# A change to a kernel

A Trainium2 kernel in raw Bass. Each change is traced through the code before it is run; then its result is given, and at the end why.

## The inputs

From the reference program:

~~~python
D_MODEL = 1024
BATCH = 1
SEQ = 256
DEPTH = 2
REL_BUCKETS = 32
REL_MAX_EXACT = 16
REL_MAX_DIST = 128
ATTN_HEADS = 8
GLA_HEADS = 4
GLA_DK = 64
GLA_DV = 128
GLA_RANK = 16
GLA_TAU = 16.0
GLA_CHUNK = 64
SWA_HEADS = ATTN_HEADS
SWA_KV_HEADS = 2
SWA_DH = 64
SWA_WINDOW = 128
MOBA_HEADS = ATTN_HEADS
MOBA_KV_HEADS = 2
MOBA_DH = 128
MOBA_BLOCK = 256
MOBA_TOPK = 3
MOBA_Q_CHUNK = 32
EPS = 1e-6
A_WIDTH = GLA_HEADS * GLA_DV
B_WIDTH = SWA_HEADS * SWA_DH
C_WIDTH = MOBA_HEADS * MOBA_DH
EVEN_WIDTH = A_WIDTH + B_WIDTH
EVEN_SPLITS = (GLA_HEADS * GLA_DK, GLA_HEADS * GLA_DK, A_WIDTH, GLA_RANK, A_WIDTH,
               B_WIDTH, SWA_KV_HEADS * SWA_DH, SWA_KV_HEADS * SWA_DH, B_WIDTH)
EVEN_COLS = 2832
ODD_SPLITS = (C_WIDTH, MOBA_KV_HEADS * MOBA_DH, MOBA_KV_HEADS * MOBA_DH, C_WIDTH)
ODD_COLS = 2560
N_EVEN = (DEPTH + 1) // 2
N_ODD = DEPTH // 2
PLE_DIM = 256
N_EVEN_2 = (DEPTH + 1) // 2
N_ODD_2 = DEPTH // 2
DA_HEADS = 4
DA_HEAD_DIM = 64
ROPE_THETA = 500000.0
def setup_inputs(seed=0):
    out = dict(first_inputs(seed))
    for name, value in second_inputs(seed + 1).items():
        if name != "x":
            out[name + "_2"] = value
    for name, value in third_inputs(seed + 2).items():
        if name != "x":
            out[name + "_3"] = value
    return out
def setup_inputs(seed=0):
    import zlib
    import numpy as np
    out = dict(_drawn_inputs(seed))
    spreads = {}
    factors = {'c_ln_b_2': 2.748,
     'attn_norm_g_3': 2.7,
     'mla_q_norm_g_3': 8.0,
     'mla_kv_norm_g_3': 8.0,
     'ffn_norm_g_3': 4.087,
     'final_norm_g_3': 2.979}
    for name, (base, spread) in spreads.items():
        noise = np.random.default_rng([zlib.crc32(name.encode()), seed]).standard_normal(out[name].shape)
        drawn = base * np.exp(spread * noise) if base else spread * noise
        out[name] = jnp.asarray(drawn.astype(out[name].dtype))
    for name, factor in factors.items():
        out[name] = (out[name] * factor).astype(out[name].dtype)
    return out
~~~

## The kernel

This version passes the check below. Parts that the changes do not touch are left out, as marked.

~~~python
import concourse.bass as bass
from concourse import mybir
F32 = mybir.dt.float32
F32R = mybir.dt.float32r
I32 = mybir.dt.int32
U32 = mybir.dt.uint32
ALU = mybir.AluOpType
ACT = mybir.ActivationFunctionType
AX_X = mybir.AxisListType.X
ENG = mybir.EngineType
ds = bass.ds
P = 128
# ... lines 13 to 15 left out
NT = SEQ // P
META = 16
KEYS3 = META + SEQ
# ... lines 19 to 33 left out
THREE = (P, P, META)
# ... lines 35 to 45 left out
    at, table = 0, {}
# ... lines 47 to 50 left out
CONSTS, N_CONST = layout(
    ("ident", P), ("tri", P), ("same", P), ("half", 2), ("tril", P), ("causal", P + SEQ),
    ("causal3", P + META + KEYS3), ("cos16", 48), ("sin16", 48), ("cos32", 96), ("sin32", 96), ("experts", NEXP),
# ... lines 54 to 70 left out
    def tell(self, ins, sem):
        ins.then_inc(sem, 1)
        self.sent[sem.num] = self.sent.get(sem.num, 0) + 1
    def told(self, sem):
        return sem, self.sent[sem.num]
    def next(self, sem, by=1):
        self.passed[sem.num] = self.passed.get(sem.num, 0) + by
        return sem, self.passed[sem.num]
# ... lines 79 to 97 left out
SIGNALS = (
# ... lines 99 to 102 left out
    "ke_made kept ki_copied ki_turned kr_copied kr_turned kv_added left line_stored logged masked masked_l "
    "meta_parts meta_turned mixed meta_cleared mla_roped normed ones_set pair_used out_stored outed p_loaded params parts_high parts_low "
    "plain pool_roped probs_turned placed prod prod_out qk_roped ranked rank_rows reduced relu_made root route_made routed router_loaded "
    "expert_stored zero_stored rows_stored0 rows_stored1 scale_spread scaled scored small_made small_out soft spatial_done spatial_loaded "
    "spread squared states sunk summed topped turned units_read var_made var_sq weighed wsn_ready x_first x_last "
    "xs_act xs_dve z_made z_scaled").split()
class Kernel:
    def __init__(self, nc, args, out):
# ... lines 111 to 116 left out
        self.consts = buf("consts", [P, N_CONST])
# ... lines 118 to 127 left out
        self.spread = nc.alloc_sbuf_tensor_at("spread", [P, NEXP, SEQ], F32R, offset=work_at + 4 * SPREAD)
# ... lines 129 to 131 left out
        self.small = buf("small", [P, 256])
        self.both_gains = self.small[:, 224:240]
        self.ps = nc.alloc_psum_tensor("ps", [P, 8, 512], F32)
# ... lines 135 to 144 left out
    def const(self, name, rows=P):
        at, width = CONSTS[name]
        return self.consts[0:rows, at:at + width]
    def col(self, name, k):
        return self.col_set(name)[:, k:k + 1]
    def col_set(self, name):
        at, width = COLS[name]
        return self.cols[:, at:at + width]
    def row(self, name):
        at, width = ROWS[name]
# ... lines 155 to 190 left out
def split_high(A, k, flow, c, i=0, halves=(0, 1)):
# ... lines 192 to 205 left out
def wait_split(T, flow, c, i=0):
# ... lines 207 to 211 left out
    T.e.matmul(out, x[0], w[0], start=start, stop=False, **more)
    T.e.matmul(out, x[0], w[1], start=False, stop=False, **more)
    return T.e.matmul(out, x[1], w[0], start=False, stop=stop, **more)
def split_high_next(A, k, c, halves=(0, 1)):
# ... lines 216 to 223 left out
def turn_pe(T, k, src, tiles, k_tiles, freed="parts_low", at=0):
    width = sum(tiles)
    banks = turn_banks(tiles, k_tiles)
    for b, ks in enumerate(banks):
        if b >= 4:
            T.e.wait_ge(*T.next(k.s[freed]))
        for n, kt in enumerate(ks):
            col = n * width
            for t, rows in enumerate(tiles):
                ins = T.e.transpose(k.ps[0:P, at + b % 4, col:col + rows], src(t, rows)[:, kt * P:(kt + 1) * P],
                                    k.const("ident", rows)[:, 0:rows])
                col += rows
        T.tell(ins, k.s["turned"])
    T.next(k.s[freed], min(4, len(banks)))
def gain_of(k, gain, kt):
    if gain in ("first", "third"):
        at = 8 * ("first", "third").index(gain) + kt
        return k.both_gains[:, at:at + 1]
    return 1.0 if gain is None else k.col(gain, kt)
def turn_act(A, k, tiles, k_tiles, high, gain=None, at=0, k0=0):
    width = sum(tiles)
    for b, ks in enumerate(turn_banks(tiles, k_tiles)):
        A.e.wait_ge(*A.next(k.s["turned"]))
        for n, kt in enumerate(ks):
            g = gain_of(k, gain, k0 + kt)
            ins = A.e.activation(high[:, kt, 0:width], k.ps[:, at + b % 4, n * width:(n + 1) * width], ACT.Copy,
# ... lines 250 to 288 left out
def turn_columns(T, k, b, t):
    for n in range(2):
        kt = 2 * b + n
        ins = T.e.transpose(k.ps[:, 4 + b, (n * NT + t) * P:(n * NT + t + 1) * P], k.h[:, t, kt * P:(kt + 1) * P],
                            k.const("ident"))
    return ins
def turn_pair(T, k, b, turned="turned"):
    turn_columns(T, k, b, 0)
    T.tell(turn_columns(T, k, b, 1), k.s[turned])
def turn_first(T, k, turned="turned"):
    turn_pair(T, k, 0, turned)
    turn_pair(T, k, 1, turned)
def turn_last(T, k, t, turned="turned"):
    for b in (2, 3):
        ins = turn_columns(T, k, b, t)
# ... lines 304 to 306 left out
    turn_dve(V, k, TWO, 4, k.xT, gain, at=4)
def turn_last_dve(V, k, gain):
    turn_dve(V, k, TWO, 4, tuple(part[:, 4:8, :] for part in k.xT), gain, at=6, k0=4)
def first_products(T, k, sem, bank):
    c = T.chunk
    high, low = k.xT
    parts = k.s["parts_low"]
    def products(t, kts):
        for kt in kts:
            x = (high[:, kt, t * P:(t + 1) * P], low[:, kt, t * P:(t + 1) * P])
            ins = times(T, k.ps[:, bank, t * CW:(t + 1) * CW], x, weights(k, c, kt * CW, CW), t == 0 and kt == 0,
                        kt == KT - 1, skip_group_check=True)
        return ins
    if sem is None:
# ... lines 321 to 328 stand in the diff
    T.e.wait_ge(k.main.split, 2 * c + 1)
    T.e.wait_ge(parts, T.passed[parts.num])
    products(0, range(4))
    if sem is not None:
        T.e.wait_ge(sem, T.passed[sem.num])
        turn_last(T, k, 1)
    products(1, range(4))
# ... lines 336 to 344 left out
def first_pairs_pe(T, k, tiles):
# ... lines 346 to 359 left out
    if len(tiles) > NT:
        T.e.wait_ge(*T.next(k.s["meta_parts"]))
        for kt in range(KT):
            x = (high[:, kt, SEQ:KEYS3], low[:, kt, SEQ:KEYS3])
            ins = times(T, k.ps[0:META, 2, 0:CW], x, weights(k, c, kt * CW, CW), kt == 0, kt == KT - 1)
# ... lines 365 to 369 left out
        ins = A.e.activation(k.work[:, SCR + t * 512:SCR + (t + 1) * 512], k.h[:, t, cols], ACT.Square,
                             accum_out=squares_of(k, 0)[:, 2 * half + t:2 * half + t + 1])
# ... lines 372 to 378 left out
        for t in range(NT):
            ins = A.e.activation(k.mix[:, t, :], gained_of(k)[:, t, :], ACT.Square,
                                 accum_out=squares_of(k, 1)[:, t:t + 1])
        A.tell(ins, k.s["squared"])
        root_act(A, k, first_scale_of(k))
    root_act(A, k, scale_of(k))
def deferred_act(A, k, gain, sem, first, last, twice=False, start=False):
# ... lines 386 to 392 stand in the diff
    turn_act(A, k, TWO, 4, k.xT[0][:, 4:8, :], gain, at=6, k0=4)
    if start:
        A.e.wait_ge(k.s["x_last"], 16)
    else:
        A.e.wait_ge(*A.next(sem, last))
    A.join()
    A.tell(square_act(A, k, 1), k.s["squared"])
# ... lines 400 to 421 left out
        ins = V.e.tensor_tensor(gained[:, t, :], k.h[:, t, :], k.wide[:, 0, :], ALU.mult)
# ... lines 423 to 441 left out
    at = WIDE_ROWS.index(name)
    A.e.dma_start(k.wide[:, 0, :], k.a["wide_rows"][:, at * D:(at + 1) * D].to_broadcast([P, D])).then_inc(
        k.s["final_loaded"], 16)
def meta_of(k):
    return k.work[0:META, 6144:6144 + D]
def meta_square_act(A, k):
    A.e.wait_ge(k.s["spatial_loaded"], 64)
    A.tell(A.e.activation(k.work[0:META, 6144 + D:6144 + 2 * D], meta_of(k), ACT.Square,
                          accum_out=k.small[0:META, 52:53]), k.s["squared"])
def meta_var_dve(V, k):
    V.e.wait_ge(*V.next(k.s["squared"]))
    V.tell(V.e.tensor_scalar(k.small[0:META, 53:54], k.small[0:META, 52:53], 1.0 / D, 1e-6, ALU.mult, ALU.add),
           k.s["var_made"])
def meta_root_act(A, k):
    A.e.wait_ge(*A.next(k.s["var_made"]))
    A.tell(A.e.activation(k.small[0:META, 54:55], k.small[0:META, 53:54], ACT.Sqrt), k.s["root"])
def meta_norm_dve(V, k):
    r = k.small[0:META, 54:55]
    newton(V, k, r, k.small[0:META, 53:54], k.small[0:META, 55:56])
    V.join()
    V.tell(V.e.tensor_scalar(meta_of(k), meta_of(k), r, None, ALU.mult), k.s["normed"])
def meta_pe(T, k):
    T.e.wait_ge(*T.next(k.s["normed"]))
    for kt in range(KT):
        ins = T.e.transpose(k.ps[:, 7, kt * META:(kt + 1) * META], meta_of(k)[:, kt * P:(kt + 1) * P],
                            k.const("ident", META)[:, 0:META])
    T.tell(ins, k.s["meta_turned"])
def meta_parts_dve(V, k):
    scaled_rows = k.work[:, 6144 + D:6144 + D + KT * META].rearrange("p (k m) -> p k m", k=KT)
    high, low = (part[:, :, SEQ:KEYS3] for part in k.xT)
    V.e.wait_ge(*V.next(k.s["meta_turned"]))
    V.step(V.e.tensor_tensor(scaled_rows, k.ps[:, 7, 0:KT * META].rearrange("p (k m) -> p k m", k=KT),
                             k.col_set("attn3").unsqueeze(2).to_broadcast([P, KT, META]), ALU.mult))
# ... lines 475 to 480 left out
class Round:
    def __init__(self, k, c0, u0, n, i=0):
# ... lines 483 to 488 left out
        self.bank, self.turned = k.ps[:, 4 + par, :], k.ps[:, 6 + par, 0:2 * P]
# ... lines 490 to 507 left out
def dense_pe(T, k, u):
# ... lines 509 to 559 left out
    for t in range(NT):
        ins = T.e.matmul(k.ps[:, 6, t * P:(t + 1) * P], k.const("tril")[:, P - 1:P].to_broadcast([P, P]),
# ... lines 562 to 581 left out
        T.tell(sums(1, t, 0, c, stop=True), k.s["ffn_made"])
    sums(0, 0, 1, c)
    T.tell(sums(1, 0, 1, c, stop=True), k.s["ffn_made"])
# ... lines 585 to 592 left out
def skip_split(A, k, flow, c, i=0):
# ... lines 594 to 628 left out
def dense_dve(V, k, u):
    flow, c0 = k.main, V.chunk
    places, sums, (high, low) = hidden_of(k)
    spread, diagonal = scale_rows(k)
# ... lines 633 to 643 left out
    for t in range(NT):
        ins = V.e.tensor_scalar(diagonal[:, t, :], k.const("ident"), scale_of(k)[:, t:t + 1], None, ALU.mult)
# ... lines 646 to 685 left out
def key_columns(dst, src):
    return ([(src(NT), META)] + [(src(t), P) for t in range(NT)], dst)
def stats(k):
    return tuple(k.small[:, at:at + 32].rearrange("p (h t) -> p h t", t=NT) for at in (64, 96, 128))
def attended(T, k):
    T.e.wait_ge(k.s["outed"], T.passed[k.s["outed"].num])
# ... lines 692 to 696 left out
class Jobs:
# ... lines 698 to 702 left out
    def pe(self, T, k, part):
        nb = len(self.banks)
        for n in part:
# ... lines 706 to 710 left out
            for src, rows in sources:
                width = src.shape[-1]
                ins = T.e.transpose(k.ps[0:width, self.banks[n % nb], at:at + P], src, k.const("ident"))
# ... lines 714 to 737 left out
class Steps:
    def __init__(self, heads, keys, q, kk, values, blocks, scale, bias, out, dv, score, prob, outs, meta=None,
                 sink=None, gate=None, paired=False):
        self.paired = paired
        self.heads, self.keys, self.q, self.kk, self.values, self.blocks = heads, keys, q, kk, values, blocks
        self.scale, self.bias, self.out, self.dv, self.sink, self.gate = scale, bias, out, dv, sink, gate
        self.score, self.prob, self.outs, self.meta = score, prob, outs, meta
        self.at, self.all = (0, keys[0]), sum(keys)
        self.one_bank = outs[0][0] == outs[1][0]
        self.pad = 0 if sink is None else 1
    def scores(self, k, h):
        return k.ps[:, self.score[h % len(self.score)], 0:self.all]
# ... lines 750 to 753 left out
    def row_of(self, k, h, t):
        if not self.pad:
            return self.logits_of(k, h, t)
        return self.padded(k, h)[:, self.at[t] + t:self.at[t] + t + self.keys[t] + 1]
    def sink_columns(self, k, h):
        return self.padded(k, h)[:, 0::self.all + 1]
    def logits_of(self, k, h, t):
        return self.logits(k, h)[:, self.at[t]:self.at[t] + self.keys[t]]
    def whole(self, t):
        return [col for col, rows in self.blocks if rows == P][:t + 1]
    def meta_rows(self, k):
        return k.ps[0:META, self.meta, 0:NT * P]
# ... lines 766 to 783 stand in the diff
        if h and a.one_bank:
            T.e.wait_ge(*T.next(k.s["outed"]))
        n = 0
        for t in range(NT):
            out = a.got(k, h)[:, t * a.dv:(t + 1) * a.dv]
            last = len(a.blocks) - NT + t
            for b in range(last + 1):
                if a.blocks[b][1] == P:
                    left, n = k.probT[:, h % 2, n, :], n + 1
                else:
# ... lines 794 to 799 stand in the diff
        T.e.wait_ge(*T.next(k.s["soft"]))
        if h >= 2 and not a.one_bank:
            T.e.wait_ge(*T.next(k.s["outed"]))
        n = 0
        for t in range(NT):
            for col in a.whole(t):
                ins = T.e.transpose(k.ps[:, bank, at + n * P:at + (n + 1) * P], a.logits_of(k, h, t)[:, col:col + P],
                                    ident)
                n += 1
# ... lines 809 to 814 stand in the diff
def exp_act(A, k, a, s):
    nmax, total, extra = stats(k)
    if s >= a.heads:
        return
    A.e.wait_ge(*A.next(k.s["topped"]))
    for t in range(NT):
        L = a.row_of(k, s, t)
        ins = A.e.activation(L, L, ACT.Exp, bias=nmax[:, s, t:t + 1], accum_out=total[:, s, t:t + 1])
    A.tell(ins, k.s["soft"])
def spread_act(A, k, a, s):
    h = s - 1
    if not 0 <= h < a.heads:
        return
    bank, at = a.prob[h % 2]
    A.e.wait_ge(*A.next(k.s["probs_turned"]))
    if h >= 2:
        A.e.wait_ge(*A.next(k.s["weighed"]))
    ins = A.e.copy(k.probT[:, h % 2, 0:3, :].rearrange("p b w -> p (b w)"), k.ps[:, bank, at:at + 3 * P])
    if a.meta:
        ins = A.e.copy(k.probM[0:META, h % 2, :, :].rearrange("p b w -> p (b w)"), a.meta_rows(k))
    A.tell(ins, k.s["spread"])
    if h == a.heads - 1:
        A.next(k.s["weighed"], 2)
def mask_dve(V, k, a, s):
    nmax, total, extra = stats(k)
    if s >= a.heads:
        return
    V.e.wait_ge(*V.next(k.s["scored"]))
    if s >= 2:
        V.e.wait_ge(*V.next(k.s["probs_turned"]))
    V.tell(V.e.scalar_tensor_tensor(a.logits(k, s), a.scores(k, s), a.scale, a.bias(s), ALU.mult, ALU.add),
           k.s["masked_l"])
    V.e.wait_ge(*V.told(k.s["masked_l"]))
# ... lines 848 to 850 left out
        ins = V.e.tensor_reduce(nmax[:, s, t:t + 1], a.row_of(k, s, t), AX_X, ALU.max, negate=True)
    V.tell(ins, k.s["topped"])
    if s == a.heads - 1:
        V.next(k.s["probs_turned"], 2)
def out_dve(V, k, a, s):
# ... lines 856 to 859 left out
    V.e.wait_ge(*V.next(k.s["soft"]))
# ... lines 861 to 865 left out
        ins = V.e.tensor_tensor(a.out(h), got, total[:, h, :].unsqueeze(2).to_broadcast([P, NT, a.dv]), ALU.mult)
# ... lines 867 to 870 left out
    V.tell(ins, k.s["outed"])
def sinks_pool(G, k):
    a = Even(k).swa(k)
    G.e.wait_ge(k.s["params"], 128)
    G.e.wait_ge(k.s["bias_made"], 1)
    for s in range(a.heads):
        if s >= 2:
            G.e.wait_ge(*G.next(k.s["soft"]))
        G.tell(G.e.tensor_copy(a.sink_columns(k, s), a.sink(s).to_broadcast([P, NT])), k.s["sunk"])
def set_up_sync(k):
    x = k.a["x"].rearrange("b (t p) d -> p (b t) d", p=P)
    k.nc.sync.dma_start(k.h[:, :, 0:512], x[:, :, 0:512]).then_inc(k.s["x_first"], 16)
    k.nc.sync.dma_start(k.h[:, :, 512:1024], x[:, :, 512:1024]).then_inc(k.s["x_last"], 16)
def set_up_act(A, k):
    a, s, e = k.a, k.s, Even(k)
# ... lines 886 to 893 stand in the diff
    A.e.dma_start(e.b_up, a["gla_b"].to_broadcast([P, 256])).then_inc(s["params"], 16)
# ... lines 895 to 904 stand in the diff
    V.tell(V.e.memset(k.small[0:33, 192:200], NEG), k.s["masked"])
    V.tell(V.e.memset(e.attT, 0.0), k.s["cleared"])
    V.e.wait_ge(k.s["x_first"], 48)
    V.e.tensor_tensor(k.both_gains[:, 0:8], k.col_set("final1"), k.col_set("mix0"), ALU.mult)
    V.step(V.e.tensor_tensor(k.both_gains[:, 8:16], k.col_set("final2"), k.col_set("attn3"), ALU.mult))
def bias_vectors_pe(T, k):
    bucket = k.logit[0:33, :, :, :].rearrange("p a t k -> p a (t k)")
    T.e.wait_ge(k.s["params"], 128)
    for kind in range(2):
        ins = T.e.matmul(k.ps[0:8, 6 + kind, 0:BIAS], k.small[0:33, 192:200], bucket[:, kind, 0:BIAS],
                         start=True, stop=True)
# ... lines 916 to 936 left out
def chunk_pe(T, k, m, tiles, after=None, within=None, bank=None):
# ... lines 938 to 940 left out
    if m >= 2:
        evac = T.next(k.s["evac"])
        if bank is None:
            T.e.wait_ge(*evac)
    for t, rows in enumerate(tiles):
        out = k.ps[0:rows, m % 2 if bank is None else bank, t * CW:(t + 1) * CW] if t < NT else k.ps[0:rows, 2, 0:CW]
# ... lines 947 to 958 left out
def evac_act(A, k, dst, m, func=None, at=None, r=None, bank=None):
    A.e.wait_ge(k.main.used, A.chunk + 1)
    got = k.ps[:, m % 2 if bank is None else bank, :].rearrange("p (t w) -> p t w", t=NT)
    at = m * CW if at is None else at
    if r is None:
        ins = A.e.activation(dst[:, :, at:at + CW], got, func or ACT.Copy)
    else:
        for t in range(NT):
            ins = A.e.activation(dst[:, t, at:at + CW], got[:, t, :], func or ACT.Copy, scale=r[:, t:t + 1])
    A.tell(ins, k.s["evac"])
    A.chunk += 1
def half_pe(T, k, n, part):
    c, t, bank = T.chunk, n % NT, n % 3
# ... lines 972 to 976 left out
    for kt in range(2 * part, 2 * part + 2):
        at = 4 * (n // 4) + kt
        x = tuple(half[:, at, t * P:(t + 1) * P] for half in k.xT)
        ins = times(T, k.ps[:, bank, :], x, weights(k, c, kt * 512, 512), kt == 0, kt == 3)
# ... lines 981 to 994 left out
def last_halves_pe(T, k, router=False):
    added = k.s["added"]
    for n in (4, 5, 6):
        for part in range(2):
# ... lines 999 to 1005 left out
    for part in range(2):
# ... lines 1007 to 1015 left out
def head_rms_act(A, k, heads):
    n = NT * heads
    A.e.wait_ge(*A.next(k.s["var_made"]))
    A.tell(A.e.activation(k.small[:, 20:20 + n], k.small[:, 12:12 + n], ACT.Sqrt), k.s["root"])
def head_rms_dve(V, k, buf, heads, gain, factor):
    n = NT * heads
    view = buf.rearrange("p t (h e) -> p t h e", h=heads)
    sq = k.work[:, 4096:4096 + n * P]
    ss, r, tmp = k.small[:, 12:12 + n], k.small[:, 20:20 + n], k.small[:, 28:28 + n]
    V.step(V.e.tensor_tensor(sq.rearrange("p (t h e) -> p t h e", t=NT, h=heads), view, view, ALU.mult))
# ... lines 1026 to 1031 left out
    rb = r.rearrange("p (t h) -> p t h", t=NT).unsqueeze(3).to_broadcast([P, NT, heads, P])
    V.step(V.e.tensor_tensor(view, view, rb, ALU.mult))
    V.join()
    for t in range(NT):
        gb = k.row(gain).unsqueeze(1).to_broadcast([P, heads, P])
        V.step(V.e.scalar_tensor_tensor(view[:, t], view[:, t], factor, gb, ALU.mult, ALU.mult))
class Even:
# ... lines 1039 to 1063 left out
    def swa(self, k):
# ... lines 1065 to 1069 left out
        return Steps(
# ... lines 1071 to 1075 left out
            gate=lambda n: pr[:, :, 1536 + head(n) * 64:1536 + (head(n) + 1) * 64], paired=True)
# ... lines 1077 to 1083 left out
        ins = times(T, k.ps[0:16, 2, 0:SEQ], w, (k.xT[0][:, kt, 0:SEQ], k.xT[1][:, kt, 0:SEQ]), kt == 0, kt == KT - 1)
# ... lines 1085 to 1088 left out
        ins = T.e.matmul(k.ps[:, 3, t * 256:(t + 1) * 256], g.downT[:, t * P:(t + 1) * P], g.up, start=True, stop=True)
    T.tell(ins, k.s["z_made"])
def sums_pe(T, k, g):
    T.e.wait_ge(*T.next(k.s["gated"]))
    for t in range(NT):
        T.e.matmul(k.ps[:, 4, t * 256:(t + 1) * 256], k.const("tri"), g.g[:, t, :], start=True, stop=True)
        T.e.matmul(k.ps[:, 5, t * 256:(t + 1) * 256], k.const("same"), g.g[:, t, :], start=True, stop=True)
        for pair in range(2):
            ins = T.e.matmul(k.ps[:, 6, (pair * NT + t) * 2:(pair * NT + t) * 2 + 2],
                             g.g[:, t, pair * P:(pair + 1) * P], k.const("half"), start=True, stop=True)
# ... lines 1099 to 1129 left out
def even_pe(T, k):
# ... lines 1131 to 1163 left out
    def after10(t):
# ... lines 1165 to 1168 left out
        if t == 1:
            heads_made_first(T, k, jobs, 2)
            T.e.wait_ge(*T.next(k.s["bias_loaded"], 32))
            step_pe(T, k, a, 0)
# ... lines 1173 to 1176 left out
    turn_pe(T, k, k.mix_tile, TWO, 4, at=1)
    step_pe(T, k, a, 1)
    heads_made(T, k)
    parts_made(T, k)
    for n in range(6):
        half_pe(T, k, n // 2, n % 2)
        step_pe(T, k, a, 2 + n)
    step_pe(T, k, a, 8)
    step_pe(T, k, a, 9)
# ... lines 1186 to 1196 left out
    evac_act(A, k, g.pr, 0, r=r)
# ... lines 1198 to 1204 left out
    A.step(A.e.activation(g.t1, g.t1, ACT.Exp, scale=-1.0))
    A.join()
    A.tell(A.e.activation(g.t1, g.t1, ACT.Ln, bias=1.0), s["logged"])
    evac_act(A, k, g.pr, 1, r=r)
# ... lines 1209 to 1211 left out
    evac_act(A, k, g.pr, 2, r=r)
# ... lines 1213 to 1215 left out
    A.e.activation(g.t2, g.b, ACT.Exp, scale=-1.0)
# ... lines 1217 to 1220 left out
    evac_act(A, k, g.pr, 3, r=r)
# ... lines 1222 to 1224 left out
    evac_act(A, k, g.pr, 4, ACT.Silu, r=r)
    split_high_next(A, k, 7)
    evac_act(A, k, g.pr, 5, ACT.Silu, r=r)
    split_high_next(A, k, 8)
    evac_act(A, k, g.pr, 6, ACT.Silu, r=r)
    A.e.wait_ge(*A.next(s["gla_made"]))
    for b in range(2):
        ins = A.e.copy(k.mix[:, :, 0:512].rearrange("p t (h u e) -> p t h u e", h=2, u=2)[:, :, :, b, :],
                       k.ps[:, 4 + b, :].rearrange("p (h t e) -> p t h e", h=2, t=NT))
    A.tell(ins, s["copied"])
    split_high_next(A, k, 9)
    evac_act(A, k, g.pr, 7, ACT.Silu, r=r)
# ... lines 1237 to 1239 left out
    evac_act(A, k, g.pr, 8, r=r)
    split_high_next(A, k, 11)
    evac_act(A, k, g.pr, 9, r=r)
    jobs_act(A, k, g.swa_jobs, SWA_BANKS, range(2))
    split_high_next(A, k, 12)
    evac_act(A, k, g.pr, 10, r=r)
    jobs_act(A, k, g.swa_jobs, SWA_BANKS, range(2, 3))
    turn_act(A, k, TWO, 4, k.xT[0], at=1)
# ... lines 1248 to 1258 left out
def even_dve(V, k):
    g, ps, s = Even(k), k.ps, k.s
# ... lines 1261 to 1266 left out
        ins = V.e.scalar_tensor_tensor(g.t2[:, t, :], g.z[:, t, :], scale_of(k)[:, t:t + 1], g.b_up, ALU.mult, ALU.add)
# ... lines 1268 to 1289 left out
    mask = k.const("tri").bitcast(U32).unsqueeze(1).to_broadcast([P, NT, P])
    for h in range(4):
        ins = V.e.copy_predicated(g.attT[:, h], mask, g.out(k, h).rearrange("p (t c) -> p t c", t=NT))
# ... lines 1293 to 1320 left out
    turn_dve(V, k, TWO, 4, k.xT, at=1)
# ... lines 1322 to 1349 left out
def odd_pe(T, k):
# ... lines 1351 to 1365 left out
    def after(m, t):
        if t == 0:
# ... lines 1368 to 1370 left out
            step_pe(T, k, a, 2 * (m - 7))
        else:
            step_pe(T, k, a, 2 * (m - 7) + 1)
    for m in (7, 8, 9):
        chunk_pe(T, k, m, TWO, lambda t, m=m: after(m, t), lambda m=m: turn_heads(m))
    T.e.wait_ge(*T.next(k.s["evac"], 2))
    jobs.pe(T, k, range(4, 5))
    T.e.wait_ge(k.s["outed"], T.passed[k.s["outed"].num] + 1)
    turn_pe(T, k, k.mix_tile, TWO, 4)
    heads_made(T, k)
    step_pe(T, k, a, 6)
# ... lines 1382 to 1384 left out
    step_pe(T, k, a, 7)
    half_pe(T, k, 1, 0)
    half_pe(T, k, 1, 1)
    step_pe(T, k, a, 8)
    half_pe(T, k, 2, 0)
    half_pe(T, k, 2, 1)
    step_pe(T, k, a, 9)
# ... lines 1392 to 1405 left out
        evac_act(A, k, o.pr, m, ACT.Silu, r=r)
# ... lines 1407 to 1409 left out
        evac_act(A, k, o.pr, m, r=r)
    split_high_next(A, k, c0 + 8)
    jobs_act(A, k, o.jobs, (2,), range(1))
    evac_act(A, k, o.pr, 6, r=r)
# ... lines 1414 to 1419 left out
        evac_act(A, k, o.pr, m, r=r)
# ... lines 1421 to 1450 left out
        for part in range(2):
# ... lines 1452 to 1506 left out
def angles_pool(G, k):
    pos = k.small[:, 202:204]
    ang, turns, part = (k.wide[:, 1, at:at + 16].rearrange("p (t f) -> p t f", t=NT) for at in (832, 880, 896))
    out = angles_of(k)[0]
    G.e.wait_ge(k.s["params"], 128)
# ... lines 1512 to 1532 left out
        ins = G.e.tensor_scalar(o, o, -3.1415925, None, ALU.max)
# ... lines 1534 to 1541 left out
def weight_dve(V, k):
    lam = k.row("lambda").rearrange("p (a b d) -> p a b d", a=2, b=2)
    prod = k.wide[:, 1, 0:128].rearrange("p (a d) -> p a d", a=2)
    V.e.wait_ge(k.s["params"], 128)
# ... lines 1546 to 1572 left out
    at = 6144
# ... lines 1574 to 1576 left out
class Mixer:
# ... lines 1578 to 1580 left out
        self.both = k.area(4096, NT, 4, 256).rearrange("p t h (c e) -> p t h c e", c=2)
# ... lines 1582 to 1585 left out
    def steps(self, k):
        def rows(h):
            return slice(64 * (h % 2), 64 * (h % 2 + 1))
        return Steps(
# ... lines 1590 to 1592 left out
            lambda h: k.const("causal"), lambda h: self.both[:, :, h // 2, h % 2, :], P,
            (3, 4), ((5, 0), (6, 0)), ((2, 0), (7, 0)), paired=True)
MIXER_BANKS = (3, 4, 5, 6)
def plain_pe(T, k, src, at):
    for b in range(2):
        for n in range(2):
            kt = 2 * b + n
            for t in range(NT):
                ins = T.e.transpose(k.ps[:, at + b, (n * NT + t) * P:(n * NT + t + 1) * P],
                                    src[:, t, kt * P:(kt + 1) * P], k.const("ident"))
# ... lines 1603 to 1608 left out
def mixer_pe(T, k):
# ... lines 1610 to 1612 left out
    for n in range(1, 4):
        chunk_pe(T, k, n, TWO, bank=2 if n == 2 else None)
# ... lines 1615 to 1620 left out
    def after5(t):
        if t == 0:
            heads_made(T, k)
        step_pe(T, k, a, t)
    chunk_pe(T, k, 5, TWO, after5)
    T.e.wait_ge(k.s["evac"], T.passed[k.s["evac"].num] + 1)
    for n in range(6, 10):
        chunk_pe(T, k, n, TWO, lambda t, n=n: step_pe(T, k, a, 2 * (n - 5) + t))
# ... lines 1629 to 1635 left out
    turn_pe(T, k, k.mix_tile, TWO, 4, at=5)
# ... lines 1637 to 1640 left out
        for part in range(2):
# ... lines 1642 to 1644 left out
def mixer_act(A, k):
# ... lines 1646 to 1649 left out
    for n in range(4):
# ... lines 1651 to 1654 left out
        evac_act(A, k, m.pr, n, r=r, bank=2 if n == 2 else None)
# ... lines 1656 to 1658 left out
    evac_act(A, k, m.pr, 4, r=r)
# ... lines 1660 to 1666 left out
    evac_act(A, k, m.pr, 10, r=r)
    head_rms_act(A, k, 4)
    plain_act(A, k, zT[:, :, 2:258], 3)
    evac_act(A, k, m.pr, 11, r=r)
    turn_act(A, k, TWO, 4, k.xT[0], at=5)
# ... lines 1672 to 1680 left out
def mixer_dve(V, k):
# ... lines 1682 to 1708 left out
    V.e.wait_ge(*V.told(k.s["outed"]))
# ... lines 1710 to 1717 left out
    def add_tap(tap):
        for h in range(4):
            o = cT[:, h, :]
            if tap == 0:
                V.step(V.e.tensor_scalar(o, zT[:, h, 0:SEQ], k.col("conv", h), None, ALU.mult))
            else:
                V.step(V.e.scalar_tensor_tensor(o, zT[:, h, tap:tap + SEQ], k.col("conv", 4 * tap + h), o, ALU.mult,
                                                ALU.add))
    add_tap(0)
    turn_dve(V, k, TWO, 4, k.xT, at=5)
# ... lines 1728 to 1803 left out
def ple_act(A, k, gain, twice=False):
# ... lines 1805 to 1813 left out
    def pair(b):
        A.e.wait_ge(*A.next(k.s["turned"]))
        for n in range(2):
            kt = 2 * b + n
            ins = A.e.activation(k.xT[0][:, kt, 0:SEQ], k.ps[:, 4 + b, n * SEQ:(n + 1) * SEQ], ACT.Copy,
# ... lines 1819 to 1823 left out
    turn_act(A, k, TWO, 2, pT[0], at=2)
# ... lines 1825 to 1868 left out
    turn_dve(V, k, TWO, 2, pT, at=2)
# ... lines 1870 to 1909 left out
        for part in range(2):
# ... lines 1911 to 1915 left out
    last_halves_pe(T, k, router=True)
# ... lines 1917 to 1925 left out
        at = WIDE_ROWS.index(name)
# ... lines 1927 to 1938 left out
        ins = A.e.activation(scr[:, t, :], z[:, t, D:2 * D], ACT.Square, bias=mu[:, t:t + 1], accum_out=var[:, t:t + 1])
# ... lines 1940 to 1950 left out
    turn_act(A, k, TWO, 4, k.xT[0], at=2)
# ... lines 1952 to 1956 left out
def spatial_dve(V, k):
# ... lines 1958 to 1976 left out
    V.step(V.e.tensor_tensor(wsT, wsT, k.const("tril").unsqueeze(1).to_broadcast([P, 8, P]), ALU.mult))
# ... lines 1978 to 1982 left out
        ins = V.e.scalar_tensor_tensor(normed_v[:, t, :], normed_v[:, t, :], r[:, t:t + 1], k.wide[:, 1, :],
                                       ALU.mult, ALU.add)
# ... lines 1985 to 1987 left out
    def groups(pair):
        V.e.wait_ge(*V.next(k.s["gated_mm"]))
        V.e.wait_ge(k.s["evac"], evac + 5 + pair)
        for g in (2 * pair, 2 * pair + 1):
            cols = slice(g * P, (g + 1) * P)
            ins = V.e.scalar_tensor_tensor(k.mix[:, :, cols], group_out(k, g).rearrange("p (t c) -> p t c", t=NT),
                                           k.col("bs", g), z[:, :, cols], ALU.add, ALU.mult)
# ... lines 1995 to 1999 left out
    turn_dve(V, k, TWO, 4, k.xT, at=2)
# ... lines 2001 to 2020 left out
        at = [MOE]
# ... lines 2022 to 2034 left out
def router_operand_act(A, k, half):
    xs = Route(k).xs
    A.e.wait_ge(k.s["heads_turned"], A.next(k.s["heads_turned"], 2)[1] - 1)
    for n in range(2):
        kt = 4 * half + n
        ins = A.e.activation(xs[:, kt, :], k.ps[:, 4 + 2 * half, n * SEQ:(n + 1) * SEQ], ACT.Copy,
                             scale=k.col("ffn1", kt))
    A.tell(ins, k.s["xs_act"])
def router_operand_dve(V, k, half):
    xs = Route(k).xs
    V.e.wait_ge(*V.next(k.s["heads_turned"], 2))
    for n in range(2):
        kt = 4 * half + 2 + n
        ins = V.e.tensor_scalar(xs[:, kt, :], k.ps[:, 5 + 2 * half, n * SEQ:(n + 1) * SEQ], k.col("ffn1", kt), None,
                                ALU.mult)
    V.tell(ins, k.s["xs_dve"])
def route_pe(T, k):
    r, ps, s = Route(k), k.ps, k.s
    def scores(kts):
        for t in range(NT):
            for kt in kts:
                ins = T.e.matmul(ps[:, 3, t * 8:(t + 1) * 8], r.xs[:, kt, t * P:(t + 1) * P], r.rw[:, kt, :],
                                 start=(t == 0 and kt == 0), stop=(kt == KT - 1), skip_group_check=True)
        return ins
# ... lines 2059 to 2063 left out
    scores(range(4))
# ... lines 2065 to 2068 left out
    T.tell(scores(range(4, 8)), s["route_made"])
    T.e.wait_ge(*T.next(s["chosen_made"]))
    T.e.matmul(ps[:, 0, 0:16], k.const("upto"), r.chosen.rearrange("p t e -> p (t e)"), start=True, stop=True)
# ... lines 2072 to 2076 left out
def route_act(A, k):
# ... lines 2078 to 2090 left out
    for t in range(NT):
        ins = A.e.activation(k.mix[:, t, :], k.h[:, t, :], ACT.Copy, scale=scale_of(k)[:, t:t + 1])
# ... lines 2093 to 2095 left out
def route_dve(V, k):
    r, ps, s, sm = Route(k), k.ps, k.s, k.small
    experts = k.const("experts")
# ... lines 2099 to 2117 left out
        ins = V.e.scalar_tensor_tensor(r.chosen[:, t, :], experts, r.idf[:, t, 1:2], r.chosen[:, t, :],
                                       ALU.is_equal, ALU.add)
# ... lines 2120 to 2164 left out
        ins = V.e.tensor_scalar(m.sel[:, t, :], m.slots, place[:, t, 0:1], None, ALU.is_equal)
    V.tell(ins, k.main.chosen)
class Moe:
    def __init__(self, k):
        self.sel, self.spread = k.area(1024, NT, P), k.spread
# ... lines 2170 to 2174 left out
        self.slots = k.const("slots")
# ... lines 2176 to 2186 left out
    return tuple(by_half(part, half) for part in slot_tokens(k, e % 2))
# ... lines 2188 to 2193 left out
def moe_pe(T, k, flow, c0, u0, read=None):
    m, ps, kept = Moe(k), k.ps, (NEXP - 1 if T.again else 0)
    ident = k.const("ident")
    def gather(bank, n):
        for kt in range(4 * n, 4 * n + 4):
            for t in range(NT):
                ins = T.e.matmul(ps[:, bank, (kt % 4) * P:(kt % 4 + 1) * P], k.mix[:, t, kt * P:(kt + 1) * P],
                                 m.sel[:, t, :], start=(t == 0), stop=(t == NT - 1))
        T.tell(ins, flow.product)
    def turn_weighted(n):
        T.e.wait_ge(*T.next(flow.weighted))
        for t in range(NT):
            ins = T.e.transpose(ps[:, n % 2, t * P:(t + 1) * P], m.weighted[:, NT * n + t, :], ident)
        T.tell(ins, flow.w_turned)
    def turn_rows(e, bank, n):
# ... lines 2209 to 2211 left out
        for kt in range(4 * n, 4 * n + 4):
            ins = T.e.transpose(ps[:, bank, (kt % 4) * P:(kt % 4 + 1) * P], k.mix[:, e % 2, kt * P:(kt + 1) * P],
                                ident)
        T.tell(ins, flow.product)
    def up(g, j, turned=None):
# ... lines 2217 to 2219 left out
        for n in range(KT // 2):
# ... lines 2221 to 2223 left out
            ins = times(T, g.bank, (x[0][:, kt, :], x[1][:, kt, :]), weights(k, c, n * 512, 512), kt == 0, kt == KT - 1)
        ins.then_inc(flow.used, 1)
    def turn(g):
        T.e.wait_ge(flow.acted, g.count())
        for f in range(2):
            ins = T.e.transpose(g.turned[:, f * P:(f + 1) * P], g.act[:, f * P:(f + 1) * P], ident)
# ... lines 2230 to 2297 left out
def moe_act(A, k, flow, c0, u0, read=None):
    m, ps, more = Moe(k), k.ps, None
    def high(u, bank, n):
        A.e.wait_ge(*A.next(flow.product))
        for kt in range(4 * n, 4 * n + 4):
            ins = A.e.activation(slot_tokens(k, u)[0][:, kt, :], ps[:, bank, (kt % 4) * P:(kt % 4 + 1) * P], ACT.Copy,
                                 scale=k.col("ffn1", kt))
        A.tell(ins, flow.part_high)
    def gates(n):
# ... lines 2307 to 2309 left out
        A.tell(A.e.activation(k.work[:, SCR:SCR + SEQ], ps[:, n % 2, 0:SEQ], ACT.Copy, accum_out=m.gate[:, n:n + 1]),
               flow.gates_made)
    def rows(e, src, half):
        A.tell(A.e.activation(out_parts(k, e, half)[0], by_half(src, half), ACT.Copy, scale=m.gate[:, e:e + 1]),
# ... lines 2314 to 2364 left out
def moe_dve(V, k, flow, c0, u0, gates, place, read=None):
# ... lines 2366 to 2374 left out
    def low(u, bank, n):
        V.e.wait_ge(*V.next(flow.part_high))
        for kt in range(4 * n, 4 * n + 4):
            ins = V.e.scalar_tensor_tensor(slot_tokens(k, u)[1][:, kt, :], ps[:, bank, (kt % 4) * P:(kt % 4 + 1) * P],
                                           k.col("ffn1", kt), slot_tokens(k, u)[0][:, kt, :].bitcast(F32),
# ... lines 2380 to 2469 left out
def moe_again_pe(T, k):
    T.e.wait_ge(*T.next(k.main.moe_added, 4))
    ident = k.const("ident")
    T.e.transpose(k.ps[:, 4, 0:P], ident, ident).then_inc(k.main.used, AHEAD)
# ... lines 2474 to 2551 left out
class Third:
    def __init__(self, k):
        w = k.work
        self.pr = pr = k.tokens(0, 2560)
        self.prm = prm = k.proj[0:META, 5120:6368]
        self.meta_rows = k.proj[:, 5120:6368]
        self.meta_values = self.meta_rows[:, 736:1248]
        self.blocks = [(0, META), (META, P), (META + P, P)]
        self.keys = (META + P, KEYS3)
        self.causal = k.const("causal3")
        self.scratch = k.mix[:, :, :].rearrange("p t d -> p (t d)")
        flat = k.wide[:, :, :].rearrange("p t d -> p (t d)")
        self.score, self.keep, self.left = (flat[:, n * 544:n * 544 + sum(self.keys)] for n in range(3))
# ... lines 2565 to 2579 left out
    def keys_job(self, dst, lo, mlo, width):
        return [(self.meta_rows[:, mlo:mlo + width], META)] + [(self.pr[:, t, lo:lo + width], P) for t in range(NT)], dst
    def mla(self, k):
        tile_of = (NT, 0, 1)
        return Steps(
            8, self.keys, lambda h, t: self.qT[0:96, h, t * P:(t + 1) * P], lambda h: self.kT[0:96, h, :],
# ... lines 2586 to 2588 left out
    def dsa(self, k):
# ... lines 2590 to 2595 left out
        return Steps(
            8, self.keys, lambda h, t: self.qsT[rows(h), h // 2, t * P:(t + 1) * P],
            lambda h: self.ksT[rows(h), h // 2, :], values, self.blocks, 64 ** -0.5, lambda h: self.keep,
            lambda h: k.mix[:, :, 512 + h * 64:512 + (h + 1) * 64], 64,
            (3, 4), ((5, 0), (6, 0)), ((5, 384), (6, 384)), 7, paired=True)
JOB_BANKS, INDEX_JOB_BANKS, INDEX_BANKS, MLA_BANKS, DSA_BANKS = (3, 4, 5), (0, 6), (6, 7), (3, 4, 5), (3, 4)
def rope3(X, k, x, heads, half, t0, scratch, step=None, off=0):
    rows, tiles, step = x.shape[0], x.shape[1], step or 2 * half
    x = x.rearrange("p t (h d) -> p t h d", d=step)
    cos, sin = (k.const(f"{name}{half}").rearrange("p (t f) -> p t f", t=NT + 1)[0:rows, t0:t0 + tiles]
                .unsqueeze(2).to_broadcast([rows, tiles, heads, half]) for name in ("cos", "sin"))
    rope(X, x[:, :, :, off:off + half], x[:, :, :, off + half:off + 2 * half], cos, sin, scratch)
def evac3_act(A, k, b3, m, mat=None, width=CW):
    A.e.wait_ge(k.main.used, A.chunk + 1)
    for t in range(NT):
        ins = A.e.activation(b3.pr[:, t, m * CW:(m + 1) * CW], k.ps[:, m % 2, t * CW:(t + 1) * CW], ACT.Copy,
                             scale=scale_of(k)[:, t:t + 1])
    if mat is not None:
        ins = A.e.copy(b3.prm[:, mat:mat + width], k.ps[0:META, 2, 0:width])
    A.tell(ins, k.s["evac"])
    A.chunk += 1
def index_pe(T, k, b3, heads):
    for h in heads:
# ... lines 2619 to 2622 left out
        for t in range(NT):
            ins = T.e.matmul(k.ps[:, INDEX_BANKS[h % 2], at:at + b3.keys[t]], b3.qiT[half, h // 2, t * P:(t + 1) * P],
                             b3.kiT[half, 0:b3.keys[t]], start=True, stop=True)
            at += b3.keys[t]
        T.tell(ins, k.s["idx_made"])
def index_act(A, k, b3, heads):
    for h in heads:
# ... lines 2630 to 2632 left out
        A.tell(A.e.activation(b3.relu[h % 2], k.ps[:, INDEX_BANKS[h % 2], 0:sum(b3.keys)], ACT.Relu,
                              scale=64 ** -0.5), k.s["relu_made"])
def index_dve(V, k, b3, heads):
    for h in heads:
# ... lines 2637 to 2640 left out
        for t in range(NT):
            cols = slice(at, at + b3.keys[t])
            if h:
                ins = V.e.scalar_tensor_tensor(b3.score[:, cols], b3.relu[h % 2][:, cols], b3.wi[:, t, h:h + 1],
                                               b3.score[:, cols], ALU.mult, ALU.add)
            else:
                ins = V.e.tensor_scalar(b3.score[:, cols], b3.relu[0][:, cols], b3.wi[:, t, 0:1], None, ALU.mult)
# ... lines 2648 to 2729 left out
def block3_pe(T, k):
# ... lines 2731 to 2788 left out
    T.e.wait_ge(k.s["masked_l"], T.passed[k.s["masked_l"].num])
# ... lines 2790 to 3039 left out
def block3_pool(G, k):
# ... lines 3041 to 3043 left out
    meta = b3.prm.unsqueeze(1)
# ... lines 3045 to 3274 left out
def host_arrays(inputs):
# ... lines 3276 to 3279 left out
    consts, buckets = shape_constants()
# ... lines 3281 to 3293 left out
~~~

## The check

Each version is built for the chip and then run in the instruction-level simulator with its race detector on. The run must end, and the outputs must be finite and agree with the reference within bounds. A version can fail by a data race, a semaphore race, a deadlock, NaN or inf, wrong values, a read of memory that it has not written, or a refusal by the build. The simulator fills memory that was never written with NaN and refuses most reads of bytes that still belong to an earlier tile.

## Change 1, to the kernel above

~~~diff
--- before.py
+++ after.py
@@ -321,8 +321,6 @@
         T.e.wait_ge(k.s["x_last"], 16)
         turn_last(T, k, 0)
         turn_last(T, k, 1)
-        for n in range(8):
-            T.e.transpose(k.ps[:, 1, 0:P], k.h[:, 0, n * P:(n + 1) * P], k.const("ident"))
     else:
         T.e.wait_ge(sem, T.passed[sem.num] - 1)
         turn_last(T, k, 0)
@@ -386,7 +384,6 @@
     turn_act(A, k, TWO, 4, k.xT[0], gain, at=4)
     if start:
         split_high(A, k, k.main, A.chunk)
-        set_up_last_act(A, k)
     A.e.wait_ge(sem, A.passed.get(sem.num, 0) + first)
     A.step(square_act(A, k, 0))
     preload(A, k, ACT.Sqrt)
@@ -766,18 +763,7 @@
     def got(self, k, h):
         bank, at = self.outs[h % 2]
         return k.ps[:, bank, at:at + NT * self.dv]
-def step_pe(T, k, a, s):
-    ident = k.const("ident")
-    if s < a.heads and not (a.paired and s % 2):
-        group = (s, s + 1) if a.paired else (s,)
-        if s >= len(a.score):
-            T.e.wait_ge(*T.next(k.s["masked_l"], len(group)))
-        for t in range(NT):
-            for h in group:
-                ins = T.e.matmul(a.scores(k, h)[:, a.at[t]:a.at[t] + a.keys[t]], a.q(h, t), a.kk(h)[:, 0:a.keys[t]],
-                                 start=True, stop=True)
-                if t == NT - 1:
-                    T.tell(ins, k.s["scored"])
+def weigh_pe(T, k, a, s):
     h = s - 2
     if h >= 0:
         T.e.wait_ge(*T.next(k.s["spread"]))
@@ -794,6 +780,8 @@
                     left = k.probM[:, h % 2, t, :]
                 ins = T.e.matmul(out, left, a.values(h, b), start=(b == 0), stop=(b == last))
         T.tell(ins, k.s["weighed"])
+def turn_probs_pe(T, k, a, s):
+    ident = k.const("ident")
     h = s - 1
     if 0 <= h < a.heads:
         bank, at = a.prob[h % 2]
@@ -809,6 +797,19 @@
             if a.meta:
                 ins = T.e.transpose(a.meta_rows(k)[:, t * P:(t + 1) * P], a.logits_of(k, h, t)[:, 0:META], ident)
         T.tell(ins, k.s["probs_turned"])
+def step_pe(T, k, a, s):
+    if s < a.heads and not (a.paired and s % 2):
+        group = (s, s + 1) if a.paired else (s,)
+        if s >= len(a.score):
+            T.e.wait_ge(*T.next(k.s["masked_l"], len(group)))
+        for t in range(NT):
+            for h in group:
+                ins = T.e.matmul(a.scores(k, h)[:, a.at[t]:a.at[t] + a.keys[t]], a.q(h, t), a.kk(h)[:, 0:a.keys[t]],
+                                 start=True, stop=True)
+                if t == NT - 1:
+                    T.tell(ins, k.s["scored"])
+    for part in ((weigh_pe, turn_probs_pe) if a.meta else (turn_probs_pe, weigh_pe)):
+        part(T, k, a, s)
     if s == a.heads + 1:
         T.next(k.s["masked_l"], len(a.score))
         T.next(k.s["outed"], 1 if a.one_bank else 2)
@@ -886,8 +887,6 @@
     A.e.dma_start(k.consts[:, 0:P], a["consts"][:, 0:P]).then_inc(s["x_first"], 16)
     A.e.dma_start(k.cols[:, :], a["cols"]).then_inc(s["x_first"], 16)
     A.e.dma_start(e.down, a["gla_down"]).then_inc(s["down_loaded"], 16)
-    A.e.wait_ge(*A.next(s["masked"]))
-    A.e.activation(k.small[0:1, 219:220], k.small[0:1, 216:217], ACT.Copy)
     A.e.dma_start(k.small[:, 200:202].bitcast(I32), a["positions"]).then_inc(s["params"], 16)
     A.e.dma_start(k.rows[:, :], a["rows"].to_broadcast([P, N_ROWS])).then_inc(s["params"], 16)
     A.e.dma_start(e.up, a["gla_up"]).then_inc(s["params"], 16)
@@ -895,10 +894,10 @@
     bucket = k.logit[0:33, :, :, :].rearrange("p a t k -> p a (t k)")
     for kind in range(2):
         A.e.dma_start(bucket[:, kind, 0:512], a["buckets"][:, kind * 512:(kind + 1) * 512]).then_inc(s["params"], 16)
+    A.e.wait_ge(*A.next(s["masked"]))
+    A.e.dma_start(k.small[0:32, 192:200], a["rel_bias"]).then_inc(s["params"], 16)
+    A.e.dma_start(k.consts[:, P:N_CONST], a["consts"][:, P:N_CONST]).then_inc(s["params"], 16)
     A.e.wait_ge(s["x_first"], 48)
-def set_up_last_act(A, k):
-    A.e.dma_start(k.small[0:32, 192:200], k.a["rel_bias"]).then_inc(k.s["params"], 16)
-    A.e.dma_start(k.consts[:, P:N_CONST], k.a["consts"][:, P:N_CONST]).then_inc(k.s["params"], 16)
 def set_up_dve(V, k):
     e = Even(k)
     V.e.memset(k.small[0:1, 216:217], 1.0)
~~~

### Trace

1. Hunks in order.
 - (a) `first_products`, the `sem is None` arm: eight transposes from `k.h[:, 0, ...]` into `k.ps[:, 1, 0:P]` are removed.
 - (b) `deferred_act`: the call of `set_up_last_act` is removed.
 - (c) `step_pe` is split into `weigh_pe` and `turn_probs_pe`. The scores stay first; the two parts then run weigh, turn if `a.meta`, else turn, weigh. Semaphores: `spread`, `soft`, `outed`, `weighed`, `probs_turned`.
 - (d) `set_up_act`: the `masked` wait moves down, and the Copy activation from `small[0:1, 216:217]` to 219 is removed.
 - (e) The `rel_bias` and `consts[:, P:N_CONST]` DMAs move from `set_up_last_act` into `set_up_act`, before the wait on `x_first`.

2. Hunk (a): does anything use bank 1 or a signal from those transposes? They carry no `T.tell`, and their output is overwritten eight times in place. The printed matmuls into chunk banks begin with a start flag (`t == 0 and kt == 0`), which clears the bank's written bits. The wait `T.e.wait_ge(k.s["x_last"], 16)` and both `turn_last` calls remain. The removed work leaves no value behind.

3. Hunks (b), (d), (e): do the counts still fit? `params` increments are positions, rows, up, b_up, two bucket halves, rel_bias and consts: 8 × 16 = 128. Waiters use `wait_ge(k.s["params"], 128)`, so the total is unchanged, and 128 means every one has landed. `x_first` gets x, ident and cols: 48, unchanged. `A.next(s["masked"])` is called once before and once after, so its value stays 1.

4. Is `small[0:32, 192:200]` still written after its memset? `V.tell(V.e.memset(k.small[0:33, 192:200], NEG), k.s["masked"])` comes before the new `A.e.wait_ge(*A.next(s["masked"]))`, which directly precedes the rel_bias DMA. Row 32 keeps NEG. V reaches that memset after only the memset of 216, with no wait, so ACT cannot hang there. Column 219 was written by the removed activation; no printed line reads it. The body of `preload` is left out; the `masked` wait still precedes any later activation on ACT, as before.

5. What ordering is lost by issuing the two DMAs early? Formerly they followed ACT's `wait_ge(s["x_first"], 48)` and the `turn_act(..., at=4)` and `split_high` in `deferred_act`, so `params` at 128 implied the waits that ACT had passed there. Now it does not. The waiters:
 - `bias_vectors_pe` reads `small[0:33, 192:200]` and `bucket`, both covered by `masked` plus `params`. It writes banks 6 and 7, while the `turn_act(..., at=4)` that the old order put first reads banks 4 and 5.
 - `sinks_pool` waits for `bias_made` too.
 - `weight_dve` is on V, whose set-up itself has `V.e.wait_ge(k.s["x_first"], 48)`.
 - `angles_pool` reads `small[:, 202:204]` and writes `wide[:, 1, 832...]`. Its middle is left out, so whether it reads anything loaded under `x_first` (cols or ident) cannot be seen. No printed line of it does.

 ACT's early work writes `xT` and weight parts, which the chunks use later and which are not the printed Pool targets. No fault on the printed lines.

6. Hunk (c), names. The score part uses no `ident`; `turn_probs_pe` defines its own. `weigh_pe` keeps `h = s - 2` and its guard; `turn_probs_pe` keeps `h = s - 1` with `0 <= h < a.heads`. At s = 0 neither part acts; at s = 1 only turn(0); at s = 9 of 8 heads only weigh(7). Each counter advances as often per head as before.

7. Can the new order deadlock? Middle trip, no meta, s = 5: scores (none, paired and odd), turn(4), weigh(3).
 - turn(4) waits soft(4). That needs `topped`, hence mask(4), which needs scored(4), issued at s = 4, and probs_turned(2), issued at s = 3.
 - ACT's spread(3) needs probs_turned(3) from s = 4 and weighed(1) from s = 3.
 - Where the outs are in two banks, turn(4) waits `outed` count 3, out(2), which needs weigh(2) from s = 4.

 None needs weigh(3). A cycle would need V to run out(3) before mask(4). The V loops and the head index in `out_dve` are left out; nothing printed shows such an order.

 Trip s = 2: turn(1) waits soft(1), whose scores came in the pair at s = 0; weigh(0) then waits spread(0), fed by turn(0) at s = 1.

 Trip s = 8: turn(7), then weigh(6). `weigh` with one bank waits out(5), fed by weigh(5) at s = 7. These waits close.

8. Is the prob bank free when turn(s−1) writes? Its last ACT reader of the same parity is spread(s−3), already waited on by weigh(s−3) at step s−1 through `T.next(k.s["spread"])`. But spread(s−2) may now run while turn(s−1) writes, which the old order forbade. For `Mixer` the pairs are `((5, 0), (6, 0))`: ACT reads bank 5 while TensorE writes 6, different banks. PSUM raises a collision only for one bank and quadrant, as the Trainium skill's PSUM page says. `swa`'s banks and the odd mixer's are left out, so a shared prob bank there cannot be seen.

9. Is the shared meta bank safe? `meta_rows` is one place for every head (bank 7 in `dsa`), and spread reads it with `A.e.copy(k.probM..., a.meta_rows(k))`. Turning first would overwrite it before spread(s−2). The selector `if a.meta` keeps weigh first there, so its `spread` wait still stands in front. `dsa`'s prob and outs share banks 5 and 6, and its order is also unchanged.

10. Does weigh lose its guard on the output bank? Two banks: weigh(h) needs out(h−2). Turn(h+1), now in front of it in the same step, waits out(h−1) for h ≥ 1, and turn(h) in the earlier step already covered h−2. Mixer outs `((2, 0), (7, 0))` are apart from prob and score banks. One bank: weigh itself still waits `outed` for h ≥ 1.

11. Buffers around it: `probT[:, h % 2]` is rewritten by spread(h) after weighed(h−2), unchanged. Logits are rewritten by mask(s) after probs_turned(s−2), which now arrives earlier but still after the reading transposes. `odd_pe` waits `T.passed[outed] + 1` after step 5: either form has passed 3, so 4, which covers heads 0 to 3; weigh(3) was issued in step 5, so it is met.

12. Weighing. No certain fault was found. The riskiest new access is turn(s−1) writing a prob bank while ACT still copies the other parity, closed in `Mixer` by `((5, 0), (6, 0))` and for meta heads by `if a.meta`. The remaining risks are hidden bank choices in the two other non-meta callers and a hidden `angles_pool` read that leaned on `x_first`; both would be data races. The forecast is a pass.

Verdict before the run: it passes the check (chance of passing: 77 in 100).

### Result

The version passed the check. It also gave the right result on a Trainium2 chip.

## Why change 1 passed

A near version failed with a data race:

~~~text
PsumBankConflict: PSUM bank conflict (core 0): PE WRITE(ps) and the earlier Activation READ(ps) both use PSUM bank 7, partitions 0-31, and nothing orders them: the earlier instruction is Activation instruction #1501 and engine PE is only synchronized with Activation instructions through #1499.
Prior Instruction I-15504 : ACT TensorCopy out=[dt.float32@probM_set:[[512, 16], [1, 256]]] in=[dt.float32@ps_set+3584:[[4096, 16], [1, 256]]]  update:S[spread]++1
[cut]
~~~

From that version to this one:

~~~diff
--- before.py
+++ after.py
@@ -764,31 +764,5 @@
         bank, at = self.outs[h % 2]
         return k.ps[:, bank, at:at + NT * self.dv]
-def step_pe(T, k, a, s):
-    ident = k.const("ident")
-    if s < a.heads and not (a.paired and s % 2):
-        group = (s, s + 1) if a.paired else (s,)
-        if s >= len(a.score):
-            T.e.wait_ge(*T.next(k.s["masked_l"], len(group)))
-        for t in range(NT):
-            for h in group:
-                ins = T.e.matmul(a.scores(k, h)[:, a.at[t]:a.at[t] + a.keys[t]], a.q(h, t), a.kk(h)[:, 0:a.keys[t]],
-                                 start=True, stop=True)
-                if t == NT - 1:
-                    T.tell(ins, k.s["scored"])
-    h = s - 1
-    if 0 <= h < a.heads:
-        bank, at = a.prob[h % 2]
-        T.e.wait_ge(*T.next(k.s["soft"]))
-        if h >= 2 and not a.one_bank:
-            T.e.wait_ge(*T.next(k.s["outed"]))
-        n = 0
-        for t in range(NT):
-            for col in a.whole(t):
-                ins = T.e.transpose(k.ps[:, bank, at + n * P:at + (n + 1) * P], a.logits_of(k, h, t)[:, col:col + P],
-                                    ident)
-                n += 1
-            if a.meta:
-                ins = T.e.transpose(a.meta_rows(k)[:, t * P:(t + 1) * P], a.logits_of(k, h, t)[:, 0:META], ident)
-        T.tell(ins, k.s["probs_turned"])
+def weigh_pe(T, k, a, s):
     h = s - 2
     if h >= 0:
@@ -807,4 +781,34 @@
                 ins = T.e.matmul(out, left, a.values(h, b), start=(b == 0), stop=(b == last))
         T.tell(ins, k.s["weighed"])
+def turn_probs_pe(T, k, a, s):
+    ident = k.const("ident")
+    h = s - 1
+    if 0 <= h < a.heads:
+        bank, at = a.prob[h % 2]
+        T.e.wait_ge(*T.next(k.s["soft"]))
+        if h >= 2 and not a.one_bank:
+            T.e.wait_ge(*T.next(k.s["outed"]))
+        n = 0
+        for t in range(NT):
+            for col in a.whole(t):
+                ins = T.e.transpose(k.ps[:, bank, at + n * P:at + (n + 1) * P], a.logits_of(k, h, t)[:, col:col + P],
+                                    ident)
+                n += 1
+            if a.meta:
+                ins = T.e.transpose(a.meta_rows(k)[:, t * P:(t + 1) * P], a.logits_of(k, h, t)[:, 0:META], ident)
+        T.tell(ins, k.s["probs_turned"])
+def step_pe(T, k, a, s):
+    if s < a.heads and not (a.paired and s % 2):
+        group = (s, s + 1) if a.paired else (s,)
+        if s >= len(a.score):
+            T.e.wait_ge(*T.next(k.s["masked_l"], len(group)))
+        for t in range(NT):
+            for h in group:
+                ins = T.e.matmul(a.scores(k, h)[:, a.at[t]:a.at[t] + a.keys[t]], a.q(h, t), a.kk(h)[:, 0:a.keys[t]],
+                                 start=True, stop=True)
+                if t == NT - 1:
+                    T.tell(ins, k.s["scored"])
+    for part in ((weigh_pe, turn_probs_pe) if a.meta else (turn_probs_pe, weigh_pe)):
+        part(T, k, a, s)
     if s == a.heads + 1:
         T.next(k.s["masked_l"], len(a.score))
~~~

The change could most easily have broken at the PSUM place that all heads of a meta attention share. `meta_rows` returns `k.ps[0:META, self.meta, 0:NT * P]`, with no head index. `turn_probs_pe` writes it for head s-1, and the `spread_act` of the step before reads it for head s-2 with `A.e.copy(k.probM[0:META, h % 2, :, :]..., a.meta_rows(k))`, then signals `spread`.

The wait on `spread` stands in `weigh_pe`. The line `for part in ((weigh_pe, turn_probs_pe) if a.meta else (turn_probs_pe, weigh_pe)):` keeps that wait ahead of the next transposes wherever `a.meta` is set.

The near version always turned before it weighed. Its message shows the loss: a PE write and an earlier Activation read on bank 7, partitions 0-31, unordered. The read named is the copy from `ps` into `probM` that updates `spread`. `dsa` passes 7 as its meta bank, so the PE write is likely the `a.meta_rows(k)` transpose of the next head.

The rule is in the message and on the PSUM page: two engines on one bank and quadrant need an order. Without meta, heads alternate prob places; the mixer's are banks 5 and 6. The other non-meta bank choices are not printed; the checker's pass covers them.

The trace in hindsight. The forecast was right, and step 9 decided it: it names the shared meta bank, the ACT copy and the `if a.meta` selector, which is what the near version lacked.

Step 11's count "after step 5: either form has passed 3, so 4" holds. The wait stands before `step_pe(T, k, a, 6)`. The odd attention's `Steps` is not printed, but by the end of step 5 `outed` has been taken three times either way: by turn(2), turn(3) and turn(4) with two output banks, or by weigh(1), weigh(2) and weigh(3) with one.

Steps 5, 7 and 8 rested on left-out lines. The pass settles for the checker the doubts about `angles_pool` and the unseen prob banks; the chip run gave the right result too.

To carry over. When a wait-carrying block is moved behind another block on the same engine, list what that wait also protected, and check first any PSUM place that is not alternated by head.
